# A change to a kernel

A Trainium2 kernel in raw Bass. Each change is traced through the code before it is run; then its result is given, and at the end why.

## The inputs

From the reference program:

~~~python
D_MODEL = 1024
BATCH = 1
SEQ = 256
DEPTH = 2
DEC_BATCH = 8
DEC_SEQ = 1
PAST_LEN = 2048
PAGE_SIZE = 128
HEAD_SIZE = 64
N_HEADS = D_MODEL // HEAD_SIZE
DECAY_LORA = 64
AAA_LORA = 64
GATE_LORA = 128
CONV_WIDTH = 31
D_FF = ((8 * D_MODEL // 3 + 127) // 128) * 128
N_EXPERTS = 8
TOP_K = 2
D_FF_EXPERT = D_FF // 2
N_RWKV = (DEPTH + 1) // 2
N_CONV = DEPTH // 2
RMS_EPS = 1e-6
LN_EPS = 1e-5
GN_EPS = 64e-5
kernel_name = "rwkv7_conformer_conv_hybrid_adaln_step"
~~~

The reference program's inputs, by name, type and shape:

~~~text
x_prompt: float32 [1, 256, 1024]
x_sample: float32 [8, 1, 1024]
state_wkv: float32 [1, 8, 16, 64, 64]
state_shift: float32 [1, 8, 1024]
state_conv: float32 [1, 8, 30, 1024]
c_prompt: float32 [1, 1024]
c_sample: float32 [8, 1024]
ada_w: float32 [2, 1024, 6144]
ada_b: float32 [2, 6144]
norm_mix_g: float32 [2, 1024]
norm_ffn_g: float32 [2, 1024]
rw_mu: float32 [1, 6, 1024]
rw_wr: float32 [1, 1024, 1024]
rw_wk: float32 [1, 1024, 1024]
rw_wv: float32 [1, 1024, 1024]
rw_wo: float32 [1, 1024, 1024]
rw_w0: float32 [1, 1024]
rw_w1: float32 [1, 1024, 64]
rw_w2: float32 [1, 64, 1024]
rw_a0: float32 [1, 1024]
rw_a1: float32 [1, 1024, 64]
rw_a2: float32 [1, 64, 1024]
rw_g1: float32 [1, 1024, 128]
rw_g2: float32 [1, 128, 1024]
rw_kk: float32 [1, 1024]
rw_ka: float32 [1, 1024]
rw_rk: float32 [1, 16, 64]
rw_lnx_g: float32 [1, 1024]
rw_lnx_b: float32 [1, 1024]
cv_pw1_w: float32 [1, 1024, 2048]
cv_pw1_b: float32 [1, 2048]
cv_dw_w: float32 [1, 31, 1024]
cv_dw_b: float32 [1, 1024]
cv_ln_g: float32 [1, 1024]
cv_ln_b: float32 [1, 1024]
cv_pw2_w: float32 [1, 1024, 1024]
cv_pw2_b: float32 [1, 1024]
ffn_w1: float32 [1, 1024, 2816]
ffn_w3: float32 [1, 1024, 2816]
ffn_w2: float32 [1, 2816, 1024]
moe_router_w: float32 [1, 1024, 8]
moe_router_b: float32 [1, 8]
moe_w1: float32 [1, 8, 1024, 1408]
moe_w3: float32 [1, 8, 1024, 1408]
moe_w2: float32 [1, 8, 1408, 1024]
final_g: float32 [1024]
final_ada_w: float32 [1024, 2048]
final_ada_b: float32 [2048]
~~~

## The kernel

This version passes the check below. Parts that the changes do not touch are left out, as marked.

~~~python
from contextlib import ExitStack
import concourse.bass as bass
from concourse import mybir
F32 = mybir.dt.float32
I32 = mybir.dt.int32
ALU = mybir.AluOpType
ACT = mybir.ActivationFunctionType
AX = mybir.AxisListType.X
D = 1024
NB = D // 128
SEQ = 256
NS = 8
T = SEQ + NS
NC = 1 + NS
C = 64
NCH = SEQ // C
CW = 31
TAPS = 18
NG = 1
NV = 6
NF = 22
NE = 8
FE = 11
CAP = 96
NJ = NE + (2 * T) // CAP
BIG = 4096.0
RMS_EPS, LN_EPS, GN_EPS = 1e-6, 1e-5, 64e-5
DECAY = -0.6065306597126334
PCOL, _n = {}, 0
for _name, _w in (("ada_b", 112), ("norm_mix_g", 16), ("norm_ffn_g", 16), ("mu", 48), ("w0", 8), ("a0", 8),
                  ("kk", 8), ("ka", 8), ("rk", 8), ("lnx_g", 8), ("lnx_b", 8), ("pw1_b", 16), ("dw_b", 8),
                  ("ln_g", 8), ("ln_b", 8), ("pw2_b", 8), ("final_g", 8), ("dw", NB * CW)):
    PCOL[_name] = _n
    _n += _w
NPAR = _n
SLOT = 2048
MSLOT = 3 * D
# ... lines 38 to 51 left out
def build(nc, io):
    ctx = ExitStack()
    with ctx:
        arena = ctx.enter_context(nc.sbuf_tensor("arena", [128, 53184], F32))
        top = [0]
        def at(off, *shape):
            n = 1
            for s in shape:
                n *= s
            v = arena[:, off:off + n]
            if len(shape) == 2:
                v = v.rearrange("p (a b) -> p a b", a=shape[0])
            if len(shape) == 3:
                v = v.rearrange("p (a b c) -> p a b c", a=shape[0], b=shape[1])
            return v
        def keep(*shape):
            n = 1
            for s in shape:
                n *= s
            v = at(top[0], *shape)
            top[0] += n
            return v
# ... lines 74 to 77 left out
        ident = keep(128)
# ... lines 79 to 98 left out
        id64 = keep(C)
# ... lines 100 to 139 left out
        ring2 = [at(base + SLOT * n, SLOT) for n in range(12)]
        r2e = base + 12 * SLOT
        ff = at(r2e, NF, T)
        cvb = r2e + NF * T
        upad = at(cvb, NB, SEQ + CW - 1)
        zz = at(cvb + NB * (SEQ + CW - 1), NB, T)
        cbuf = at(cvb + NB * (SEQ + CW - 1) + 2112, NB * NS, CW)
        cprd = at(cvb + NB * (SEQ + CW - 1) + 2112 + NB * NS * CW, NB * NS, CW)
        gtap = at(cvb + NB * (SEQ + CW - 1) + 2112 + 2 * NB * NS * CW, 2, SEQ)
        glf = at(cvb, 2, T)
        gl = at(r2e, 2, T)
        NDG = (NF * T - 2 * T) // 128
        diag = at(r2e + 2 * T, NDG, 128)
        ring3 = [at(base + MSLOT * n, MSLOT) for n in range(FE)]
        mo = base + FE * MSLOT
        htm = at(mo, 3, D)
        he = at(mo + 3072, FE, CAP)
        sel = at(mo + 3072 + 1056, 3, CAP)
        selg = at(mo + 3072 + 1056 + 288, 3, CAP)
# ... lines 159 to 182 left out
        jobi = ctx.enter_context(nc.sbuf_tensor("jobi", [1, 8], I32))
        bank = [ctx.enter_context(nc.psum_tensor(f"bank{n}", [128, 512], F32)) for n in range(8)]
        SEMS = """czero slots consts masks c_in csil par_in x_in lora_in shift_in conv_in router_in ada_mm ada_row ada_tr ada_ev
            square norm_sum norm_root hmul hadd hsamp hscaled xx xi kk_sq rk_prod p1_ready expc zeros e_P e_PT
            e_M32 e_M64 e_U1 e_NT e_QBT e_QKT e_U2 e_U3 e_T4 e_U4 e_T5 e_U5 e_U6 e_P2 e_P2T e_P4 e_P4T e_P8
            e_Btm e_Ktm e_Vtm e_W e_W2 e_X e_SA e_Y e_S0 s_in s_out s_terms s_read s_fold heads_ready
            gn_square gn_sum gn_root gn_rstd gn_mid gn_out ff_up ff_h x_new glu_gate glu_mm conv_done tap
            tap_g tapped_g diag conv_mm conv_ev ln_mean ln_centered ln_square ln_root ln_scaled z_ready logits
            tokmajor tok_ev ranks_in ranked sel selg gath xe_ev w13 sil hev job y_ev sel_t selt_ev scat
            scat_ev curr curg x_job diff ediff joblist y_out shift_o wkv_o conv_o shb_ready table dve_chain
            pool_chain""".split()
        sems = {name: ctx.enter_context(nc.semaphore(name)) for name in SEMS}
        S = sems.__getitem__
        slot_in = [ctx.enter_context(nc.semaphore(f"slot_in{n}")) for n in range(12)]
        mslot_in = [ctx.enter_context(nc.semaphore(f"mslot_in{n}")) for n in range(FE)]
        cfull = [ctx.enter_context(nc.semaphore(f"chunk_bank_full{n}")) for n in range(4)]
        pfull = [ctx.enter_context(nc.semaphore(f"out_bank_full{n}")) for n in range(2)]
        pfree = [ctx.enter_context(nc.semaphore(f"out_bank_free{n}")) for n in range(2)]
        def wait(eng, name, val):
            if not (isinstance(val, int) and val <= 0):
                eng.wait_ge(sems[name], val)
        plan, n_first = plan_stream()
        piece_of, occupant, used = {}, {}, [0] * 12
        before = []
        for key, w, s in plan:
# ... lines 208 to 211 left out
            piece_of[key] = (ring[s][:, 0:w], s, 16 * used[s])
        def pc(name, b, n=1):
            o = PCOL[name] + b
            return par[:, o:o + n]
        HEAD = """M MT X- q NT P2 P2T q SA- q QBT U2 P4 P4T q Y- S- QKT U3
            P8 sample_a Btm U4 Ktm Vtm q T4 q W q sample_b U5 sample_a q T5 q W2 q U6 sample_b""".split()
        STEPS, half, n_sa, n_sb = [], 2 * 6, 0, 0
        def ada_half():
            nonlocal half
            STEPS.append(("ada" if half % 2 else "half", half // 2, half % 2))
            half += 1
# ... lines 223 to 242 left out
        GORD = [st_[1:] for st_ in STEPS if st_[0] == "prod"]
        GK = {key: k for k, key in enumerate(GORD)}
        LAST = {"M": "P", "MT": "M64", "S": "S0"}
        def gbank(c, nm):
            k = GK[c, nm]
            return bank[2 + k % 4], k % 4, k // 4 + 1
        def gfree(c, nm):
            k = GK[c, nm] - 4
            if k < 0:
                return None
            c, nm = GORD[k]
            return "e_" + LAST.get(nm, nm), c + 1 + (nm == "S")
        PORD = []
# ... lines 256 to 259 left out
        PK = {key: k for k, key in enumerate(PORD)}
        def pbank(key):
            k = PK[key]
            return bank[k % 2], k % 2, k // 2 + 1
        def pwait_full(eng, key):
            eng.wait_ge(pfull[pbank(key)[1]], pbank(key)[2])
        def pwait_taken(eng, key):
            eng.wait_ge(pfree[pbank(key)[1]], pbank(key)[2])
        def consumed(eng, key):
# ... lines 269 to 273 left out
            elif kind in ("wo", "pw2"):
                pwait_full(eng, (kind, 2 * n + 1))
            elif kind == "g2":
                pwait_full(eng, ("g2", NB - 1))
            elif kind == "up":
                eng.wait_ge(S("ff_up"), n + 1)
            elif kind == "pw1":
                eng.wait_ge(S("glu_mm"), n + 1)
            elif kind == "down":
                pwait_full(eng, ("down", n // 2))
        DIAGS = sorted({CW * m for m in range(NB - NV)} | {q for q in range(NDG, CW * (NB - NV), NDG)})
        TAPS_V = []
        for n in range(NG, NV, 2):
            TAPS_V += [(n + q, w) for w in range(CW) for q in range(min(2, NV - n))]
        TAP_AT = {t: k for k, t in enumerate(TAPS_V)}
        SCAT = (6, 2, 3, 7)
        TOK = [(t * (T // 3), (t + 1) * (T // 3)) for t in range(3)]
        block = ctx.enter_context(nc.Block())
        @block.sync
        def _(sp):
# ... lines 294 to 324 left out
            def stream(expert, j):
                for f in range(FE):
                    sp.wait_ge(S("job"), (j - 1) * FE + f + 1)
                    sp.dma_start(ring3[f], io["moe"][bass.ds(expert * FE + f, 1), :, :]
                                 .rearrange("a p n -> (a p) n")).then_inc(mslot_in[f], 16)
# ... lines 330 to 347 left out
        def _(pe):
            def arrived(key):
                dst, s, v = piece_of[key]
                pe.wait_ge(slot_in[s], v)
                return dst
            def pstart(key):
                b, i, u = pbank(key)
                if u > 1:
                    pe.wait_ge(pfree[i], u - 1)
                return b
            def pdone(key, ins):
                ins.then_inc(pfull[pbank(key)[1]], 1)
            def folded(m):
                pe.wait_ge(S("ada_row"), m + 1)
                wait(pe, "ada_ev", m)
                for j in range(4):
                    o = (m % 2) * 4 * NC + j * NC
                    for g in range(4):
                        c = j * 128 + 32 * g
                        ins = pe.matmul(bank[7][32 * g:32 * g + 32, o:o + NC], arow[:, m % 2, c:c + 32], fold,
                                        start=True, stop=True)
                ins.then_inc(S("ada_tr"), 1)
            def ada(n, halves=range(2)):
                if n < 28:
                    wait(pe, "ada_row", n)
                    for p in halves:
                        w = arrived(("ada", 2 * n + p)).rearrange("p (k c) -> p k c", k=4)
                        for g in range(4):
                            ins = pe.matmul(bank[6][32 * g:32 * g + 32, :], csil[:, 4 * p + g, :], w[:, g, :],
                                            start=(p == 0), stop=(p == 1))
                        ins.then_inc(S("ada_mm"), 1)
                if n and n != 4 and 1 in halves:
                    folded(n - 1)
            sums = [0]
            def channel_sum(src, ready, blocks=range(NB), b=bank[7]):
                for z, k in enumerate(blocks):
                    ready(k)
                    ins = pe.matmul(b[:, 128:128 + T], ones, src[:, k, :], start=(z == 0), stop=(z == NB - 1))
                ins.then_inc(S("norm_sum"), 1)
            def squares(i):
                return lambda k: pe.wait_ge(S("square"), NB * (i - 1) + k + 1)
            def modulated(i):
                def ready(k):
                    pe.wait_ge(S("hadd"), NB * (i - 1) + k + 1)
                    if k == 0:
                        pe.wait_ge(S("hsamp"), i)
                return ready
            def dense(nm, keyf, rhs, blocks=range(NB), ready=None):
                for n in blocks:
                    b = pstart((nm, n))
                    w = arrived(keyf(n // 2)).rearrange("p (o k c) -> p o k c", o=2, k=NB)
                    for k in range(NB):
                        if ready and n == 0:
                            ready(k)
                        ins = pe.matmul(b[:, 0:T], w[:, n % 2, k, :], rhs(k), start=(k == 0), stop=(k == NB - 1))
                    pdone((nm, n), ins)
            def heads_sum(nm, src):
                for n in range(NB):
                    b = pstart((nm, n))
                    pdone((nm, n), pe.matmul(b[:, 0:T], bdones, src[:, n, :], start=True, stop=True))
# ... lines 408 to 444 left out
            NEED = {
# ... lines 446 to 449 left out
            def tiles(c, nm):
                i = c % 2
                a, b, k, r = (v[:, :, C * c:C * c + C] for v in (btt, att, ktt, rt))
                return {
                    "M": [(a, b)], "MT": [(b, a)], "NT": [(k, a)], "QBT": [(b, r)], "QKT": [(k, r)],
                    "P2": [(pt_, p_)], "P2T": [(p_, pt_)], "U2": [(pp_, uu[i])], "P4": [(ppt, pp_)],
                    "P4T": [(pp_, ppt)], "U3": [(p4_, uu[i])], "P8": [(p4t, p4_)], "U4": [(pp_, uu[i])],
                    "W": [(m32, tt_)], "U5": [(ww_, uu[i])], "W2": [(m64, tt_)], "U6": [(ww_, uu[i])],
                    "X": [(a, s0st), (nt[i], vtm[i])], "SA": [(uu[i], xst)],
                    "Y": [(s0st, r), (sast, qbt[i]), (vtm[i], qkt[i])], "S": [(btm[i], sast), (ktm[i], vtm[i])]}[nm]
            def turned(c, nm):
                b, k, v = (v[:, :, C * c:C * c + C] for v in (att, ktt, vt))
                return {"Btm": b, "Ktm": k, "Vtm": v, "T4": uu[c % 2], "T5": uu[c % 2]}.get(nm)
# ... lines 463 to 522 left out
            def hidden(nm, keyf, count, taken, full, ready):
                for n in range(count):
                    b, b2 = pstart((nm, n)), bank[4 + n % 2]
                    wait(pe, taken, n - 1)
                    w = arrived(keyf(n)).rearrange("p (o k c) -> p o k c", o=2, k=NB)
                    for k in range(NB):
                        if n == 0:
                            ready(k)
                        ins = pe.matmul(b[:, 0:T], w[:, 0, k, :], h[:, k, 1:T + 1], start=(k == 0), stop=(k == NB - 1))
                    pdone((nm, n), ins)
                    for k in range(NB):
                        ins = pe.matmul(b2[:, 0:T], w[:, 1, k, :], h[:, k, 1:T + 1], start=(k == 0), stop=(k == NB - 1))
                    ins.then_inc(S(full), 1)
            hidden("up", lambda n: ("up", n), NF, "ff_h", "ff_up", modulated(2))
            for n in range(NB):
                b = pstart(("down", n))
                for hh in range(2):
                    w = arrived(("down", 2 * n + hh)).rearrange("p (k c) -> p k c", k=FE)
                    for k in range(FE):
                        if n == 0:
                            pe.wait_ge(S("ff_h"), FE * hh + k + 1)
                        ins = pe.matmul(b[:, 0:T], w[:, k, :], ff[:, FE * hh + k, :], start=(hh == 0 and k == 0),
                                        stop=(hh == 1 and k == FE - 1))
                pdone(("down", n), ins)
            channel_sum(scr, squares(3))
            hidden("pw1", lambda n: ("pw1", n), NB, "glu_gate", "glu_mm", modulated(3))
            for m in range(NB - NV):
                pwait_taken(pe, ("pw1", NV + m))
                for w in range(CW):
                    q = CW * m + w
                    if w == 0 or q in DIAGS:
                        pe.wait_ge(S("diag"), sum(d <= q for d in DIAGS))
                    ins = pe.matmul(bank[2 + m][:, 0:SEQ], diag[:, q % NDG, :], upad[:, NV + m, w:w + SEQ],
                                    start=(w == 0), stop=(w == CW - 1))
                ins.then_inc(S("conv_mm"), 1)
            pe.wait_ge(S("conv_done"), 1)
            def convolved(k):
                if k < NG:
                    pe.wait_ge(S("tap_g"), (k + 1) * CW)
                elif k < NV:
                    pe.wait_ge(S("tap"), TAP_AT[k, CW - 1] + 1)
                else:
                    pe.wait_ge(S("conv_ev"), k - NV + 1)
            channel_sum(zz, convolved, list(range(NG, NV - 2)) + list(range(NV, NB)) + list(range(NG)) + [NV - 2, NV - 1])
            channel_sum(scr, lambda k: pe.wait_ge(S("ln_square"), k + 1))
            dense("pw2", lambda m: ("pw2", m), lambda k: zz[:, k, :], ready=lambda k: pe.wait_ge(S("z_ready"), k + 1))
            channel_sum(scr, squares(4))
            pe.wait_ge(S("router_in"), 32)
            ready = modulated(4)
            pwait_taken(pe, ("pw2", NB - 1))
            pwait_taken(pe, ("pw2", NB - 2))
            for t, (a, b_) in enumerate(TOK):
# ... lines 575 to 579 left out
                ins = pe.matmul(o, ones[0:1, 0:b_ - a], rbr[0:1, :], start=False, stop=True)
            ins.then_inc(S("logits"), 1)
            for t, (a, b_) in enumerate(TOK):
                for g in range(2):
                    q = 2 * t + g
                    wait(pe, "tok_ev", q - 1)
                    for j in range(4):
                        ins = pe.transpose(bank[2 + q % 2][0:b_ - a, 128 * j:128 * j + 128],
# ... lines 588 to 600 left out
            def gather(j):
                pe.wait_ge(S("sel"), j + 1)
                for g in range(2):
                    for q in range(4):
                        for t, (a, b_) in enumerate(TOK):
                            for c in range(0, 128, 64):
                                d = 128 * (4 * g + q) + c
                                ins = pe.matmul(bank[4 + g][c:c + 64, CAP * q:CAP * q + CAP],
                                                htm[0:b_ - a, t, d:d + 64], sel[0:b_ - a, t, :],
                                                start=(t == 0), stop=(t == 2))
                    ins.then_inc(S("gath"), 1)
            def down(j, f):
                pe.wait_ge(S("hev"), j * FE + f + 1)
                if f == 0:
                    wait(pe, "scat_ev", j * NB)
                for o in range(2):
                    ins = pe.matmul(bank[2 + o][0:CAP, :], he[:, f, :],
                                    ring3[f][:, 2 * D + 512 * o:2 * D + 512 * o + 512], start=(f == 0),
                                    stop=(f == FE - 1))
                ins.then_inc(S("job"), 1)
            def job(j):
# ... lines 622 to 637 left out
                pe.wait_ge(S("selg"), j + 1)
                wait(pe, "scat_ev", j * NB)
                for t, (a, b_) in enumerate(TOK):
                    ins = pe.transpose(bank[7][0:CAP, a:b_], selg[0:b_ - a, t, :], ident[0:b_ - a, 0:b_ - a])
# ... lines 642 to 644 left out
                for n in range(NB):
                    if n >= 4:
                        pe.wait_ge(S("scat_ev"), j * NB + n - 3)
                    pe.matmul(bank[SCAT[n % 4]][:, 0:T], yout[0:CAP, 128 * n:128 * n + 128], selt[0:CAP, :],
                              start=True, stop=True).then_inc(S("scat"), 1)
            gather(0)
            job(0)
# ... lines 652 to 660 left out
        def _(act):
            A = act.activation
            def taken(key, ins):
                ins.then_inc(pfree[pbank(key)[1]], 1)
            def pcopy(key, out, func=ACT.Copy, rows=128, cols=T, **kw):
                pwait_full(act, key)
                b = pbank(key)[0]
                taken(key, A(out, b[0:rows, 0:cols], func, **kw))
            def ada(n):
                if n >= 28:
                    return
                act.wait_ge(S("ada_mm"), 2 * n + 2)
                wait(act, "ada_tr", n - 1)
                A(arow[:, n % 2, :], bank[6][:, :], ACT.Copy).then_inc(S("ada_row"), 1)
            def norm(i, sums, shift, dst, after=None):
                if i == 5:
                    act.wait_ge(S("x_new"), 1)
                square(after)
                root(i, sums)
                shifted(i, shift, dst)
            tables = [0]
            def table(func):
                wait(act, "table", tables[0])
                tables[0] += 1
                A(tset[:, 1:2], tset[:, 0:1], func).then_inc(S("table"), 1)
            def square(after):
                table(ACT.Sqrt)
                for k in range(NB):
                    if after:
                        pwait_taken(act, (after, k))
                    A(scr[:, k, :], x[:, k, :], ACT.Square).then_inc(S("square"), 1)
            def root(i, sums):
                act.wait_ge(S("norm_sum"), sums)
                A(rtmp, bank[5 if i == 1 else 7][:, 128:128 + T], ACT.Sqrt, bias=eps[:, 0:1], scale=1.0 / D)\
                    .then_inc(S("norm_root"), 1)
            def shifted(i, shift, dst):
                for k in range(NB):
                    act.wait_ge(S("hmul"), (i - 1) * NB + k + 1)
                    A(dst(k)[:, 0:SEQ], dst(k)[:, 0:SEQ], ACT.Identity, bias=mod[:, shift + k, 0:1])\
                        .then_inc(S("hadd"), 1)
# ... lines 701 to 746 left out
            COPY = {"P2": pp_, "P2T": ppt, "P4": p4_, "P4T": p4t, "P8": pp_, "Btm": btm, "Ktm": ktm, "Vtm": vtm,
                    "T4": tt_, "T5": tt_, "W": ww_, "W2": ww_, "X": xst, "SA": sast}
            for step in STEPS:
# ... lines 750 to 758 left out
                elif step[0] == "prod":
                    _, c, nm = step
                    if nm in COPY or nm == "Y":
# ... lines 762 to 764 left out
                        dst = dst[c % 2] if isinstance(dst, list) else dst
                        A(dst[:, :, :], b.rearrange("p (a b) -> p a b", a=NB), ACT.Copy).then_inc(S("e_" + nm), 1)
            act.wait_ge(S("e_S0"), NCH + 1)
            act.dma_start(io["wkv_out"], s0st[:, :, :]).then_inc(S("wkv_o"), 16)
# ... lines 769 to 772 left out
            act.wait_ge(S("gn_sum"), 1)
            A(gsd[0:16, :], bank[6][0:16, 0:T], ACT.Sqrt, bias=eps[0:16, 1:2], scale=1.0 / C).then_inc(S("gn_root"), 1)
            norm(2, 2, 24, hk, "wo")
            for n in range(NF):
                wait(act, "ff_h", n - 1)
                pcopy(("up", n), glf[:, n % 2, :], ACT.Silu)
            norm(3, 3, 48, hk, "down")
            for n in range(NB):
                act.wait_ge(S("glu_mm"), n + 1)
                if n >= 2:
                    pwait_taken(act, ("pw1", n - 2))
                A(gl[:, n % 2, :], bank[4 + n % 2][:, 0:T], ACT.Sigmoid, bias=pc("pw1_b", NB + n))\
                    .then_inc(S("glu_gate"), 1)
            pwait_taken(act, ("pw1", NB - 1))
            act.dma_start(io["convp"], upad[:, :, SEQ:SEQ + CW - 1]).then_inc(S("conv_o"), 16)
            act.dma_start(io["convs"], cbuf[:, :, 1:CW]).then_inc(S("conv_o"), 16)
            table(ACT.Sqrt)
            for m in range(NB - NV):
                act.wait_ge(S("conv_mm"), m + 1)
                A(zz[:, NV + m, 0:SEQ], bank[2 + m][:, 0:SEQ], ACT.Identity, bias=pc("dw_b", NV + m))\
                    .then_inc(S("conv_ev"), 1)
            act.wait_ge(S("norm_sum"), 4)
            A(rtmp, bank[7][:, 128:128 + T], ACT.Copy, scale=1.0 / D).then_inc(S("ln_mean"), 1)
            for n in range(NB):
                act.wait_ge(S("ln_centered"), n + 1)
                A(scr[:, n, :], zz[:, n, :], ACT.Square).then_inc(S("ln_square"), 1)
            act.wait_ge(S("norm_sum"), 5)
            A(rtmp, bank[7][:, 128:128 + T], ACT.Sqrt, bias=eps[:, 2:3], scale=1.0 / D).then_inc(S("ln_root"), 1)
            for n in range(NB):
                act.wait_ge(S("ln_scaled"), n + 1)
                A(zz[:, n, :], zz[:, n, :], ACT.Silu, bias=pc("ln_b", n), scale=pc("ln_g", n))\
                    .then_inc(S("z_ready"), 1)
            norm(4, 6, 72, hk, "pw2")
            act.wait_ge(S("conv_o"), 32)
# ... lines 807 to 814 left out
            def gathered(j):
                for g in range(2):
                    act.wait_ge(S("gath"), j * 2 + g + 1)
                    A(h[:, 4 * g:4 * g + 4, 0:CAP], bank[4 + g][:, 0:4 * CAP].rearrange("p (a b) -> p a b", a=4),
                      ACT.Copy).then_inc(S("xe_ev"), 1)
            def job(j):
                for f in range(FE):
# ... lines 822 to 824 left out
                    else:
                        wait(act, "hev", j * FE + f - 1)
                    A(silm[:, f % 2, :], bank[f % 2][:, 0:CAP], ACT.Silu).then_inc(S("sil"), 1)
                act.wait_ge(S("job"), (j + 1) * FE)
                wait(act, "scat", j * NB)
                for o in range(2):
                    A(yout[0:CAP, 512 * o:512 * o + 512], bank[2 + o][0:CAP, :], ACT.Copy).then_inc(S("y_ev"), 1)
                gathered(j + 1)
                act.wait_ge(S("sel_t"), j + 1)
                A(selt[0:CAP, :], bank[7][0:CAP, 0:T], ACT.Copy).then_inc(S("selt_ev"), 1)
            gathered(0)
            job(0)
# ... lines 837 to 845 left out
        def _(dve):
            chain = [0]
            def link(ins):
                chain[0] += 1
                ins.then_inc(S("dve_chain"), 1)
                dve.wait_ge(S("dve_chain"), chain[0])
            TT, TS, STT = dve.tensor_tensor, dve.tensor_scalar, dve.scalar_tensor_tensor
            def bc(v, n):
                return v.unsqueeze(2).to_broadcast([v.shape[0], v.shape[1], n])
            def mid(v, n):
                return v.unsqueeze(1).to_broadcast([v.shape[0], n, v.shape[1]])
            def ada(n):
                if n:
                    m = n - 1
                    dve.wait_ge(S("ada_tr"), m + 1)
                    o = (m % 2) * 4 * NC
                    TT(mod[:, 4 * m:4 * m + 4, :], bank[7][:, o:o + 4 * NC].rearrange("p (a b) -> p a b", a=4),
                       bc(adab[:, 4 * m:4 * m + 4], NC), ALU.add).then_inc(S("ada_ev"), 1)
            adab = par[:, PCOL["ada_b"]:PCOL["ada_b"] + 112]
            def norm(i, shift, scale, g, dst, wide):
                dve.wait_ge(S("ada_ev"), 4 if i == 1 else 28)
                link(STT(gain[:, :, :], mod[:, scale:scale + NB, :], 1.0, bc(g, NC), ALU.add, ALU.mult))
                link(TT(smt[:, 0, :, :], x[:, :, SEQ:T], gain[:, :, 1:NC], ALU.mult))
# ... lines 869 to 871 left out
                for k in range(NB):
# ... lines 873 to 877 left out
                    if k == 1:
                        dve.wait_ge(S("hscaled"), i)
                        TT(wide, smt[:, 1, :, :], mod[:, shift:shift + NB, 1:NC], ALU.add).then_inc(S("hsamp"), 1)
            def residual(b, n, gate, done, bias=None):
                g0, gs = mod[:, gate + n, 0:1], mod[:, gate + n, 1:NC]
                if bias is None:
                    STT(x[:, n, 0:SEQ], b[:, 0:SEQ], g0, x[:, n, 0:SEQ], ALU.mult, ALU.add)
                    link(TT(smt[:, 0, n, :], b[:, SEQ:T], gs, ALU.mult))
                else:
                    TS(scr[:, n, 0:SEQ], b[:, 0:SEQ], bias, g0, ALU.add, ALU.mult)
                    link(STT(smt[:, 0, n, :], b[:, SEQ:T], bias, gs, ALU.add, ALU.mult))
                    TT(x[:, n, 0:SEQ], scr[:, n, 0:SEQ], x[:, n, 0:SEQ], ALU.add)
                done(TT(x[:, n, SEQ:T], smt[:, 0, n, :], x[:, n, SEQ:T], ALU.add))
            def taken(key):
                return lambda ins: ins.then_inc(pfree[pbank(key)[1]], 1)
# ... lines 893 to 912 left out
            def mixture(q, m, after):
                if after:
                    pwait_full(dve, after)
                for k in range(NB):
                    ins = STT(xi[q % 2][:, k, :], xx[:, k, :], pc("mu", m * NB + k), h[:, k, 1:T + 1],
                              ALU.mult, ALU.add)
                ins.then_inc(S("xi"), 1)
# ... lines 920 to 949 left out
            link(TT(tmp[:, :, :], rt[:, :, :], ktt[:, :, :], ALU.mult))
            TT(tmp[:, :, :], tmp[:, :, :], bc(pc("rk", 0, NB), T), ALU.mult).then_inc(S("rk_prod"), 1)
            dve.wait_ge(S("expc"), 3)
            for k, v in enumerate((rt, ex, ktt, None, btt, att)):
# ... lines 954 to 968 left out
            MASK = {"M": [(p_, m_p, "P")], "MT": [(pt_, m_pt, "PT"), (m32, m_32t, "M32"), (m64, m_64t, "M64")],
                    "NT": [(nt, m_su, "NT")], "QBT": [(qbt, m_iu, "QBT")], "QKT": [(qkt, m_iu, "QKT")]}
            for step in STEPS:
# ... lines 972 to 981 left out
                elif step[0] == "prod":
# ... lines 983 to 985 left out
                    if nm in MASK:
# ... lines 987 to 990 left out
                        if nm == "MT":
                            dve.wait_ge(S("e_PT"), c + 1)
                            TT(uu[c % 2][:, :, :], pt_[:, :, :], mid(id64, NB), ALU.add).then_inc(S("e_U1"), 1)
                    elif nm[0] == "U":
                        dve.wait_ge(S("e_U" + str(int(nm[1]) - 1)), c + 1)
# ... lines 996 to 1029 left out
            def x_done():
                dve.tensor_copy(eps[:, 3:4], x[:, NB - 1, T - 1:T]).then_inc(S("x_new"), 1)
# ... lines 1032 to 1045 left out
            dve.wait_ge(S("wkv_o"), 16)
            dve.memset(upad[:, :, 0:CW - 1], 0.0)
            dve.wait_ge(S("conv_in"), 16)
            dwp = par[:, PCOL["dw"]:PCOL["dw"] + NB * CW].rearrange("p (n w) -> p n w", n=NB)
            taps = TAPS_V
            done = [0]
            def convolve(upto):
                for k in range(done[0], upto):
                    n, w = taps[k]
                    if w == 0:
                        pwait_taken(dve, ("pw1", n))
                        ins = TS(zz[:, n, 0:SEQ], upad[:, n, 0:SEQ], dwp[:, n, 0:1], pc("dw_b", n), ALU.mult, ALU.add)
                    else:
                        dve.wait_ge(S("tap"), TAP_AT[n, w - 1] + 1)
                        ins = STT(zz[:, n, 0:SEQ], upad[:, n, w:w + SEQ], dwp[:, n, w:w + 1], zz[:, n, 0:SEQ],
                                  ALU.mult, ALU.add)
                    ins.then_inc(S("tap"), 1)
                done[0] = upto
            for n in range(NB):
                dve.wait_ge(S("glu_gate"), n + 1)
                pwait_full(dve, ("pw1", n))
                b = pbank(("pw1", n))[0]
                STT(upad[:, n, CW - 1:CW - 1 + SEQ], b[:, 0:SEQ], pc("pw1_b", n), gl[:, n % 2, 0:SEQ], ALU.add, ALU.mult)
                taken(("pw1", n))(STT(cbuf[:, n * NS:(n + 1) * NS, CW - 1], b[:, SEQ:T], pc("pw1_b", n),
                                      gl[:, n % 2, SEQ:T], ALU.add, ALU.mult))
                there = [k for k, (m, w) in enumerate(taps) if m > n] + [len(taps)]
                convolve(max(done[0], min(there[0], TAPS * (n - NG + 1))))
            pwait_taken(dve, ("pw1", NB - 1))
            link(TT(cprd.rearrange("p (n b) w -> p n b w", n=NB), cbuf.rearrange("p (n b) w -> p n b w", n=NB),
                    dwp.unsqueeze(2).to_broadcast([128, NB, NS, CW]), ALU.mult))
            link(dve.tensor_reduce(smt[:, 0, :, :].rearrange("p a b -> p (a b)"), cprd[:, :, :], AX, ALU.add))
            TT(zz[:, :, SEQ:T], smt[:, 0, :, :], bc(pc("dw_b", 0, NB), NS), ALU.add).then_inc(S("conv_done"), 1)
            convolve(len(taps))
            dve.wait_ge(S("ln_mean"), 1)
            dve.wait_ge(S("conv_done"), 1)
            dve.wait_ge(S("tap"), len(taps))
            dve.wait_ge(S("conv_ev"), NB - NV)
            dve.wait_ge(S("tap_g"), NG * CW)
            for n in range(NB):
                TT(zz[:, n, :], zz[:, n, :], rtmp, ALU.subtract).then_inc(S("ln_centered"), 1)
            dve.wait_ge(S("ln_root"), 1)
            dve.wait_ge(S("ln_centered"), NB)
            link(dve.reciprocal(rstd, rtmp))
            for n in range(NB):
                TT(zz[:, n, :], zz[:, n, :], rstd, ALU.mult).then_inc(S("ln_scaled"), 1)
            for n in range(NB):
                pwait_full(dve, ("pw2", n))
                residual(pbank(("pw2", n))[0], n, 64, taken(("pw2", n)), bias=pc("pw2_b", n))
            pwait_taken(dve, ("pw2", NB - 1))
            pwait_taken(dve, ("pw2", NB - 2))
            norm(4, 72, 80, pc("norm_ffn_g", NB, NB), lambda k: h[:, k, 1:T + 1], h[:, :, SEQ + 1:T + 1])
            link(dve.memset(lg[:, :, :], 0.0))
            dve.wait_ge(S("logits"), 1)
            b0 = bank[0][:, 0:48].rearrange("p (t e) -> p t e", t=3)
            link(dve.tensor_copy(lg[0:T // 3, :, :], b0[0:T // 3, :, 0:NE]))
            def best(src, m, oh):
                link(dve.tensor_reduce(m, src[:, :, :], AX, ALU.max))
                link(TT(sc1[:, :, :], src[:, :, :], bc(m, NE), ALU.is_equal))
                link(TT(sc1[:, :, :], sc1[:, :, :], mid(iota_e, 3), ALU.mult))
                link(dve.tensor_reduce(cur[:, 0:3], sc1[:, :, :], AX, ALU.max))
                link(TT(oh[:, :, :], sc1[:, :, :], bc(cur[:, 0:3], NE), ALU.is_equal))
# ... lines 1107 to 1120 left out
            def pick(j):
                dve.tensor_copy(cur[:, 0:3].unsqueeze(2), jr[:, :, bass.ds(j, 1)]).then_inc(S("curr"), 1)
                dve.wait_ge(S("curr"), j + 1)
                for t in range(3):
                    ins = TS(sel[:, t, :], iota_c, cur[:, t:t + 1], None, ALU.is_equal)
                ins.then_inc(S("sel"), 1)
# ... lines 1127 to 1153 left out
            def job(j):
                dve.tensor_copy(cur[:, 3:6].unsqueeze(2), jg[:, :, bass.ds(j, 1)]).then_inc(S("curg"), 1)
                dve.wait_ge(S("curg"), j + 1)
                wait(dve, "sel_t", j)
                for t in range(3):
                    ins = TS(selg[:, t, :], iota_c, cur[:, t:t + 1], cur[:, 3 + t:4 + t], ALU.is_equal, ALU.mult)
# ... lines 1160 to 1184 left out
        def _(pool):
            chain = [0]
            def link(ins):
                chain[0] += 1
                ins.then_inc(S("pool_chain"), 1)
                pool.wait_ge(S("pool_chain"), chain[0])
            AS = pool.affine_select
            def where(out, src, base_, step, cm, op=ALU.is_ge, fill=0.0):
                pat = [[step, out.shape[1]]] if isinstance(step, int) else step
                link(AS(out=out, in_=src, compare_op=op, fill=fill, base=base_, pattern=pat, channel_multiplier=cm))
# ... lines 1195 to 1232 left out
            pool.iota(eidx, pattern=[[0, 2], [1, NE]], base=0, channel_multiplier=0,
                      allow_small_or_imprecise_dtypes=True).then_inc(S("masks"), 1)
            pool.wait_ge(S("masks"), 1)
            pool.wait_ge(S("zeros"), 1)
            TTp = pool.tensor_tensor
            def vec(k, hp):
                return smp[:, k * NB + hp, :].unsqueeze(2).to_broadcast([128, NS, C])
            def load(hp):
                if hp >= 2:
                    pool.wait_ge(S("s_out"), 16 * (hp - 1))
                pool.dma_start(sst[hp % 2][:, :, :], io["state"][hp]).then_inc(S("s_in"), 16)
            def terms(hp):
                s = sst[hp % 2]
                pool.wait_ge(S("s_in"), 16 * (hp + 1))
                if hp:
                    pwait_full(pool, ("smp", 3 * hp - 1))
                TTp(sq1[:, :, :], s[:, :, :], vec(4, hp), ALU.mult).then_inc(S("s_terms"), 1)
                TTp(sq2[:, :, :], id64.unsqueeze(1).to_broadcast([128, NS, C]), vec(3, hp), ALU.mult)\
                    .then_inc(S("s_terms"), 1)
# ... lines 1252 to 1262 left out
            for step in STEPS:
                if step[0] == "sample_a":
# ... lines 1265 to 1275 left out
                    if hp:
                        pool.wait_ge(S("s_fold"), hp)
                    TTp(sq3[:, :, :], s[:, :, :], vec(0, hp), ALU.mult).then_inc(S("s_read"), 1)
                    pool.dma_start(io["state_out"][hp], s[:, :, :]).then_inc(S("s_out"), 16)
                    if hp + 1 < NB:
                        terms(hp + 1)
            pwait_full(pool, ("down", NB - 1))
            pdw = par[:, PCOL["dw"]:PCOL["dw"] + NB * CW]
            for q, end in zip(DIAGS, DIAGS[1:] + [CW * (NB - NV)]):
                for a, e in ((q, min(end, q - q % NDG + NDG)), (q - q % NDG + NDG, end)):
                    if a < e:
                        if a >= NDG:
                            pool.wait_ge(S("conv_mm"), (e - 1 - NDG) // CW + 1)
                        n = e - a
                        ins = TTp(diag[:, a % NDG:a % NDG + n, :], ident.unsqueeze(1).to_broadcast([128, n, 128]),
                                  pdw[:, NV * CW + a:NV * CW + e].unsqueeze(2).to_broadcast([128, n, 128]), ALU.mult)
                ins.then_inc(S("diag"), 1)
                if q == DIAGS[0]:
                    for n in range(NG):
                        pwait_taken(pool, ("pw1", n))
                        for w in range(CW):
                            k = n * CW + w
                            if k >= 2:
                                pool.wait_ge(S("tap_g"), k - 1)
                            pool.tensor_scalar(gtap[:, k % 2, :], upad[:, n, w:w + SEQ], pc("dw", k),
                                               pc("dw_b", n) if w == 0 else 0.0, ALU.mult, ALU.add)\
                                .then_inc(S("tapped_g"), 1)
                            pool.wait_ge(S("tapped_g"), k + 1)
                            z = zz[:, n, 0:SEQ]
                            if w == 0:
                                ins = pool.tensor_copy(z, gtap[:, k % 2, :])
                            else:
                                pool.wait_ge(S("tap_g"), k)
                                ins = TTp(z, z, gtap[:, k % 2, :], ALU.add)
                            ins.then_inc(S("tap_g"), 1)
            pwait_full(pool, ("pw2", 0))
            pool.iota(iota_c, pattern=[[1, CAP]], base=0, channel_multiplier=0, allow_small_or_imprecise_dtypes=True)\
                .then_inc(S("slots"), 1)
def _blocks(w):
    k, n = w.shape
    return w.reshape(k // 128, 128, n // 128, 128).transpose(2, 1, 0, 3)
def _rows(v):
    return v.reshape(-1, 128).T
def _cols(w):
    n = w.shape[1] // 512
    return w.reshape(2, 4, 128, n, 512).transpose(3, 0, 2, 1, 4).reshape(2 * n, 128, 4 * 512)
# ... lines 1322 to 1330 left out
    both = lambda u, v: np.concatenate([_blocks(u).reshape(-1, 128, u.shape[0]), _blocks(v).reshape(-1, 128, v.shape[0])], 2)
# ... lines 1332 to 1343 left out
    dw = f["cv_dw_w"][0].reshape(CW, NB, 128).transpose(2, 1, 0).reshape(128, NB * CW)
# ... lines 1345 to 1354 left out
_OUTS = {"y": (128, NB, T), "shift_out": (128, NB, NC), "wkv_out": (128, NB, C), "state_out": (NB, 128, NS, C),
         "convp": (128, NB, CW - 1), "convs": (128, NB * NS, CW - 1)}
def kernel(**inputs):
# ... lines 1358 to 1362 left out
    io = {k: nc.dram_tensor("in_" + k, a.shape, mybir.dt.from_np(a.dtype), kind="ExternalInput").ap()
          for k, a in arrays.items()}
    io.update({k: nc.dram_tensor("out_" + k, s, F32, kind="ExternalOutput").ap() for k, s in _OUTS.items()})
# ... lines 1366 to 1377 left out
~~~

## The check

Each version is built for the chip and then run in the instruction-level simulator with its race detector on. The run must end, and the outputs must be finite and agree with the reference within bounds. A version can fail by a data race, a semaphore race, a deadlock, NaN or inf, wrong values, a read of memory that it has not written, or a refusal by the build. The simulator fills memory that was never written with NaN and refuses most reads of bytes that still belong to an earlier tile.

## Change 1, to the kernel above

~~~diff
--- before.py
+++ after.py
@@ -15,9 +15,8 @@
 C = 64
 NCH = SEQ // C
 CW = 31
-TAPS = 18
-NG = 1
-NV = 6
+TAPS = 15
+NV = 5
 NF = 22
 NE = 8
 FE = 11
@@ -145,11 +144,12 @@
         zz = at(cvb + NB * (SEQ + CW - 1), NB, T)
         cbuf = at(cvb + NB * (SEQ + CW - 1) + 2112, NB * NS, CW)
         cprd = at(cvb + NB * (SEQ + CW - 1) + 2112 + NB * NS * CW, NB * NS, CW)
-        gtap = at(cvb + NB * (SEQ + CW - 1) + 2112 + 2 * NB * NS * CW, 2, SEQ)
+        zodd = at(cvb + NB * (SEQ + CW - 1) + 2112 + 2 * NB * NS * CW, SEQ)
+        zr = at(cvb + NB * (SEQ + CW - 1) + 2112 + 2 * NB * NS * CW + SEQ, 2, 2, SEQ)
         glf = at(cvb, 2, T)
         gl = at(r2e, 2, T)
-        NDG = (NF * T - 2 * T) // 128
-        diag = at(r2e + 2 * T, NDG, 128)
+        NDG = (NF * T - 2 * T) // C
+        diag = at(r2e + 2 * T, NDG, C)
         ring3 = [at(base + MSLOT * n, MSLOT) for n in range(FE)]
         mo = base + FE * MSLOT
         htm = at(mo, 3, D)
@@ -187,7 +187,7 @@
             e_M32 e_M64 e_U1 e_NT e_QBT e_QKT e_U2 e_U3 e_T4 e_U4 e_T5 e_U5 e_U6 e_P2 e_P2T e_P4 e_P4T e_P8
             e_Btm e_Ktm e_Vtm e_W e_W2 e_X e_SA e_Y e_S0 s_in s_out s_terms s_read s_fold heads_ready
             gn_square gn_sum gn_root gn_rstd gn_mid gn_out ff_up ff_h x_new glu_gate glu_mm conv_done tap
-            tap_g tapped_g diag conv_mm conv_ev ln_mean ln_centered ln_square ln_root ln_scaled z_ready logits
+            diag conv_mm conv_rot conv_fold conv_ev ln_mean ln_centered ln_square ln_root ln_scaled z_ready logits
             tokmajor tok_ev ranks_in ranked sel selg gath xe_ev w13 sil hev job y_ev sel_t selt_ev scat
             scat_ev curr curg x_job diff ediff joblist y_out shift_o wkv_o conv_o shb_ready table dve_chain
             pool_chain""".split()
@@ -282,9 +282,9 @@
             elif kind == "down":
                 pwait_full(eng, ("down", n // 2))
         DIAGS = sorted({CW * m for m in range(NB - NV)} | {q for q in range(NDG, CW * (NB - NV), NDG)})
-        TAPS_V = []
-        for n in range(NG, NV, 2):
-            TAPS_V += [(n + q, w) for w in range(CW) for q in range(min(2, NV - n))]
+        TAPS_V = [(0, w) for w in range(CW + 1)]
+        for n in range(1, NV, 2):
+            TAPS_V += [(n + q, w) for w in range(CW) for q in range(2)]
         TAP_AT = {t: k for k, t in enumerate(TAPS_V)}
         SCAT = (6, 2, 3, 7)
         TOK = [(t * (T // 3), (t + 1) * (T // 3)) for t in range(3)]
@@ -546,24 +546,44 @@
                 pdone(("down", n), ins)
             channel_sum(scr, squares(3))
             hidden("pw1", lambda n: ("pw1", n), NB, "glu_gate", "glu_mm", modulated(3))
-            for m in range(NB - NV):
+            def taps(m):
+                if m >= 2:
+                    pe.wait_ge(S("conv_rot"), 2 * (m - 1))
                 pwait_taken(pe, ("pw1", NV + m))
-                for w in range(CW):
-                    q = CW * m + w
-                    if w == 0 or q in DIAGS:
-                        pe.wait_ge(S("diag"), sum(d <= q for d in DIAGS))
-                    ins = pe.matmul(bank[2 + m][:, 0:SEQ], diag[:, q % NDG, :], upad[:, NV + m, w:w + SEQ],
-                                    start=(w == 0), stop=(w == CW - 1))
+                done = set()
+                for w in range(0, CW, 2):
+                    for s, r in ((0, 0), (1, 1), (1, 0), (0, 1)):
+                        if w + s == CW:
+                            continue
+                        q = CW * m + w + s
+                        need = sum(d <= q for d in DIAGS)
+                        if need not in done:
+                            pe.wait_ge(S("diag"), need)
+                            done.add(need)
+                        p = slice(64 * r, 64 * r + 64)
+                        ins = pe.matmul(bank[2 + 4 * (m % 2) + r][64 * s:64 * s + 64, 0:SEQ], diag[p, q % NDG, :],
+                                        upad[p, NV + m, w + s:w + s + SEQ], start=(w == 0), stop=(w + s >= CW - 2))
                 ins.then_inc(S("conv_mm"), 1)
+            def fold_taps(m):
+                pe.wait_ge(S("conv_rot"), 2 * (m + 1))
+                pe.wait_ge(S("glu_gate"), NB)
+                wait(pe, "conv_ev", m - 1)
+                for r in range(2):
+                    ins = pe.matmul(bank[4 + m % 2][64 * r:64 * r + 64, 0:SEQ], id64, zr[:, m % 2, r, :],
+                                    start=True, stop=True)
+                ins.then_inc(S("conv_fold"), 1)
+            taps(0)
+            for m in range(1, NB - NV):
+                taps(m)
+                fold_taps(m - 1)
+            fold_taps(NB - NV - 1)
             pe.wait_ge(S("conv_done"), 1)
             def convolved(k):
-                if k < NG:
-                    pe.wait_ge(S("tap_g"), (k + 1) * CW)
-                elif k < NV:
-                    pe.wait_ge(S("tap"), TAP_AT[k, CW - 1] + 1)
+                if k < NV:
+                    pe.wait_ge(S("tap"), TAP_AT[k, CW - 1 if k else CW] + 1)
                 else:
                     pe.wait_ge(S("conv_ev"), k - NV + 1)
-            channel_sum(zz, convolved, list(range(NG, NV - 2)) + list(range(NV, NB)) + list(range(NG)) + [NV - 2, NV - 1])
+            channel_sum(zz, convolved, [0, 1, 2] + list(range(NV, NB)) + [3, 4])
             channel_sum(scr, lambda k: pe.wait_ge(S("ln_square"), k + 1))
             dense("pw2", lambda m: ("pw2", m), lambda k: zz[:, k, :], ready=lambda k: pe.wait_ge(S("z_ready"), k + 1))
             channel_sum(scr, squares(4))
@@ -787,10 +807,21 @@
             act.dma_start(io["convp"], upad[:, :, SEQ:SEQ + CW - 1]).then_inc(S("conv_o"), 16)
             act.dma_start(io["convs"], cbuf[:, :, 1:CW]).then_inc(S("conv_o"), 16)
             table(ACT.Sqrt)
-            for m in range(NB - NV):
+            def rotated(m):
                 act.wait_ge(S("conv_mm"), m + 1)
-                A(zz[:, NV + m, 0:SEQ], bank[2 + m][:, 0:SEQ], ACT.Identity, bias=pc("dw_b", NV + m))\
+                wait(act, "conv_fold", m - 1)
+                for r in range(2):
+                    A(zr[:, m % 2, r, :], bank[2 + 4 * (m % 2) + r][:, 0:SEQ], ACT.Copy)\
+                        .then_inc(S("conv_rot"), 1)
+            def block_out(m):
+                act.wait_ge(S("conv_fold"), m + 1)
+                A(zz[:, NV + m, 0:SEQ], bank[4 + m % 2][:, 0:SEQ], ACT.Identity, bias=pc("dw_b", NV + m))\
                     .then_inc(S("conv_ev"), 1)
+            rotated(0)
+            for m in range(1, NB - NV):
+                rotated(m)
+                block_out(m - 1)
+            block_out(NB - NV - 1)
             act.wait_ge(S("norm_sum"), 4)
             A(rtmp, bank[7][:, 128:128 + T], ACT.Copy, scale=1.0 / D).then_inc(S("ln_mean"), 1)
             for n in range(NB):
@@ -1052,13 +1083,18 @@
             def convolve(upto):
                 for k in range(done[0], upto):
                     n, w = taps[k]
+                    z = zodd if n == 0 and w % 2 else zz[:, n, 0:SEQ]
                     if w == 0:
                         pwait_taken(dve, ("pw1", n))
-                        ins = TS(zz[:, n, 0:SEQ], upad[:, n, 0:SEQ], dwp[:, n, 0:1], pc("dw_b", n), ALU.mult, ALU.add)
+                        ins = TS(z, upad[:, n, 0:SEQ], dwp[:, n, 0:1], pc("dw_b", n), ALU.mult, ALU.add)
+                    elif n == 0 and w == 1:
+                        ins = TS(z, upad[:, n, 1:1 + SEQ], dwp[:, n, 1:2], None, ALU.mult)
+                    elif n == 0 and w == CW:
+                        dve.wait_ge(S("tap"), TAP_AT[n, w - 1] + 1)
+                        ins = TT(zz[:, n, 0:SEQ], zz[:, n, 0:SEQ], zodd, ALU.add)
                     else:
-                        dve.wait_ge(S("tap"), TAP_AT[n, w - 1] + 1)
-                        ins = STT(zz[:, n, 0:SEQ], upad[:, n, w:w + SEQ], dwp[:, n, w:w + 1], zz[:, n, 0:SEQ],
-                                  ALU.mult, ALU.add)
+                        dve.wait_ge(S("tap"), TAP_AT[n, w - (1 if n else 2)] + 1)
+                        ins = STT(z, upad[:, n, w:w + SEQ], dwp[:, n, w:w + 1], z, ALU.mult, ALU.add)
                     ins.then_inc(S("tap"), 1)
                 done[0] = upto
             for n in range(NB):
@@ -1069,7 +1105,7 @@
                 taken(("pw1", n))(STT(cbuf[:, n * NS:(n + 1) * NS, CW - 1], b[:, SEQ:T], pc("pw1_b", n),
                                       gl[:, n % 2, SEQ:T], ALU.add, ALU.mult))
                 there = [k for k, (m, w) in enumerate(taps) if m > n] + [len(taps)]
-                convolve(max(done[0], min(there[0], TAPS * (n - NG + 1))))
+                convolve(max(done[0], min(there[0], TAPS * (n + 1))))
             pwait_taken(dve, ("pw1", NB - 1))
             link(TT(cprd.rearrange("p (n b) w -> p n b w", n=NB), cbuf.rearrange("p (n b) w -> p n b w", n=NB),
                     dwp.unsqueeze(2).to_broadcast([128, NB, NS, CW]), ALU.mult))
@@ -1080,7 +1116,6 @@
             dve.wait_ge(S("conv_done"), 1)
             dve.wait_ge(S("tap"), len(taps))
             dve.wait_ge(S("conv_ev"), NB - NV)
-            dve.wait_ge(S("tap_g"), NG * CW)
             for n in range(NB):
                 TT(zz[:, n, :], zz[:, n, :], rtmp, ALU.subtract).then_inc(S("ln_centered"), 1)
             dve.wait_ge(S("ln_root"), 1)
@@ -1287,27 +1322,9 @@
                         if a >= NDG:
                             pool.wait_ge(S("conv_mm"), (e - 1 - NDG) // CW + 1)
                         n = e - a
-                        ins = TTp(diag[:, a % NDG:a % NDG + n, :], ident.unsqueeze(1).to_broadcast([128, n, 128]),
-                                  pdw[:, NV * CW + a:NV * CW + e].unsqueeze(2).to_broadcast([128, n, 128]), ALU.mult)
+                        ins = TTp(diag[:, a % NDG:a % NDG + n, :], id64.unsqueeze(1).to_broadcast([128, n, C]),
+                                  pdw[:, NV * CW + a:NV * CW + e].unsqueeze(2).to_broadcast([128, n, C]), ALU.mult)
                 ins.then_inc(S("diag"), 1)
-                if q == DIAGS[0]:
-                    for n in range(NG):
-                        pwait_taken(pool, ("pw1", n))
-                        for w in range(CW):
-                            k = n * CW + w
-                            if k >= 2:
-                                pool.wait_ge(S("tap_g"), k - 1)
-                            pool.tensor_scalar(gtap[:, k % 2, :], upad[:, n, w:w + SEQ], pc("dw", k),
-                                               pc("dw_b", n) if w == 0 else 0.0, ALU.mult, ALU.add)\
-                                .then_inc(S("tapped_g"), 1)
-                            pool.wait_ge(S("tapped_g"), k + 1)
-                            z = zz[:, n, 0:SEQ]
-                            if w == 0:
-                                ins = pool.tensor_copy(z, gtap[:, k % 2, :])
-                            else:
-                                pool.wait_ge(S("tap_g"), k)
-                                ins = TTp(z, z, gtap[:, k % 2, :], ALU.add)
-                            ins.then_inc(S("tap_g"), 1)
             pwait_full(pool, ("pw2", 0))
             pool.iota(iota_c, pattern=[[1, CAP]], base=0, channel_multiplier=0, allow_small_or_imprecise_dtypes=True)\
                 .then_inc(S("slots"), 1)
~~~

### Trace

1. Hunks in order.
   - Constants: TAPS 15, NV 5, NG removed.
   - Arena: `gtap` becomes `zodd` (256 columns) and `zr` (2,2,256); `diag` becomes NDG matrices 64 wide.
   - Semaphores: `tap_g`, `tapped_g` out; `conv_rot`, `conv_fold` in.
   - `TAPS_V`: block 0 gets 32 entries, then blocks (1,2) and (3,4).
   - PE: `taps`, `fold_taps`, `convolved` and the channel order; banks 2, 3, 6, 7 and 4, 5.
   - ACT: `rotated`, `block_out`.
   - DVE: block 0 uses two accumulators; pacing; one wait removed.
   - Pool: 64-wide diagonals; tap loop removed.

2. Names. NG appeared in `TAPS_V`, `convolved`, the channel list, the pacing, the `tap_g` wait and the Pool loop; each is rewritten or gone. The same holds for `tap_g` and `tapped_g` on the printed lines. `zodd` is first written at tap (0,1) and read at (0,3); `zr` is written by `rotated` before `fold_taps` reads it.

3. Space. NDG = (5808-528)//64 = 82, so `diag` ends at r2e+528+5248 = r2e+5776, below cvb = r2e+5808. After cvb: 2288+2112+3968 = 8368; `zodd` ends at 8624, `zr` at 9648, where `gtap` ended at 8880. Relative to `base` the end is 24576+5808+9648 = 40032. The arena is 53184, but `base` is set in omitted lines, so the total cannot be formed; growth is 3 KiB a partition. Earlier or later tenants of the 768 new columns are also partly unseen. The later `iota_c` on Pool waits for `("pw2", 0)` full, which follows all convolution reads.

4. Diagonal schedule. DIAGS = [0,31,62,82]. Pool builds (0,31), (31,62), (62,82), (82,93). Only the last has a >= 82: it rewrites slots 0..10 after `conv_mm` >= (92-82)//31+1 = 1. Those slots held taps 0..10 of m=0, finished by then. PE reaches `conv_mm` 1 needing only diag 1, so no cycle. `pdw` runs from 155 to 248 = 8*31. On PE, m=0 needs 1 throughout (q up to 30), m=1 needs 2, and m=2 needs 3, then 4 at q=82 (w=20). Does the order q, q+1, q+1, q skip a wait? `done` only skips a value already waited for. Each needed value is awaited before its first use.

5. Tap arithmetic. `id64` added across all 128 partitions to `pt_` via `mid(id64, NB)` implies a 64-wide identity in each half; its construction is omitted. Then `diag[p, q, :]` with rows 64r..64r+63 maps channel 64r+j to output j. Bank r receives even taps on partitions 0-63 and odd taps on 64-127. At w=0 all four matmuls start; stop falls at 28+1=29 for odd and 30 for even taps. At w=30 s=1 is skipped, so 31 taps in all. `upad` slice ends at 30+256=286, its exact width. The fold with K=128 and M=64 sums both halves into partitions 64r..64r+63, so each channel gets all its taps once. ACT adds `dw_b` once.

6. Do row tiles collide in PSUM? The Trainium skill's PSUM page says different row tiles may not write one bank at once, while column tiles may. Bank index contains r, so each bank sees one row tile and two column tiles at partitions 0 and 64. Zero regions are bank by quadrant, so s=1's start leaves s=0 alone. The final increment is on (s=0, r=1); the TensorE page states that matmuls complete in program order, so it covers all four groups.

7. Bank reuse. PE order: taps0 (2,3), taps1 (6,7), fold0 (4), taps2 (2,3), fold1 (5), fold2 (4). ACT order: rot0, rot1, out0, rot2, out1, out2.
   - taps2 waits `conv_rot` >= 2, so rot0 has read banks 2 and 3.
   - fold0 waits `conv_rot` 2 and `glu_gate` 8, so Sigmoid is through with 4 and 5.
   - fold1 waits 4; fold2 waits 6 and `conv_ev` 1, so out0 has read bank 4.
   - rot2 waits `conv_fold` 1 before rewriting `zr` slot 0.
   
   Bank 7 held norm 3's sum: its ACT read increments `norm_root`, and the printed chain `hmul`, `hadd` leads to PE's `modulated(3)`; the omitted norm lines hold the middle link. Bank 6's GroupNorm read likewise precedes wo and everything after. Channel sum into bank 7 comes after `conv_rot` 4, when rot1 has drained it. Every rewrite has a wait carrying its last reader.

8. Could PE and ACT wait in a ring? rot0 needs taps0; fold0 needs rot0; taps2 needs rot0; rot2 needs taps2 and fold0; out1 needs fold1, which needs rot1; fold2 needs rot2 and out0. ACT places out0 before rot2, with fold0 before taps2 on PE. ACT's preceding `pwait_taken(act, ("pw1", NB - 1))` depends on DVE, whose loop needs only pw1 results and `glu_gate`. The order unwinds.

9. DVE taps. Indices: block 0 at 0..31, blocks 1 and 2 at 32..93, blocks 3 and 4 at 94..155.
   - w=0 writes `zz` with bias; w=1 writes `zodd` by one multiply with a `None` second scalar, the form `pick` already uses.
   - w=2 waits tap 1; w=3 waits tap 2, the write of `zodd`.
   - w=30 waits tap 29. w=31 evaluates z to `zodd`, but the branch `w == CW` is reached first: it waits tap 31 and adds `zodd` to `zz`. The last `zodd` write is index 29.
   - (1,1) at 34 waits index 32, count 33; (4,30) at 155 waits 154.
   
   The sum for block 0 covers 16 even and 15 odd taps. Operands are [128,256] fp32 in SBUF from partition 0, so no quadrant mismatch.

10. Pacing. n=0: min(32,15)=15; n=1: min(33,30)=30; n=2: min(94,45)=45; n=3: min(95,60)=60; n=7: 120; afterwards 156. Index 32, block 1, runs at n=2, after upad 1 is written; index 33 likewise after upad 2. Each first tap waits for its block's taken count; (0,1) follows that wait. No block is read early.

11. Removed Pool loop. Its waits were pw1 taken, `tap_g` and `tapped_g`; all guarded only its own `gtap`, `upad` and `zz` accesses. Block 0's reader now waits tap 32, and DVE's centering waits tap 156 and `conv_ev` 3. Pool has only the diagonals before `iota_c`. PE's direct `id64` read follows a diag wait, and Pool read `id64` to make diag, so it is ordered.

12. Channel order [0,1,2,5,6,7,3,4] names eight distinct blocks, with start on the first and stop on the eighth. Waits: tap 32, 93, 94; conv_ev 1, 2, 3; tap 155, 156. `conv_done` covers the sample columns.

13. Weighing. No fault follows from the printed lines. The riskiest new access is taps2 and later sums reusing banks 2, 3 and 7 behind ACT's reads; `pe.wait_ge(S("conv_rot"), 2 * (m - 1))` and the fold's `2 * (m + 1)` close it. The residue is the unseen `base` and tenants under the longer `zr`. The forecast is a pass.

Verdict before the run: it passes the check (chance of passing: 83 in 100).

### Result

The version passed the check. It also gave the right result on a Trainium2 chip.

## Why change 1 passed

A near version failed with a data race:

~~~text
PsumBankConflict: PSUM bank conflict (core 0): Activation READ(bank2) and the earlier PE WRITE(bank2) both use PSUM bank 2, partitions 0-31, and nothing orders them: the earlier instruction is PE instruction #3715 and engine Activation is only synchronized with PE instructions through #3702.
Prior Instruction I-5147 :  PE Matmult out=[dt.float32@bank2_set+256:[[512, 64], [1, 256]]] in=[dt.float32@arena_set+44073:[[53184, 64], [1, 256]], dt.float32@arena_set+39439:[[53184, 64], [1, 64]]] start_tensor_calc=False stop_tensor_calc=False tile_size=(64, 64) tile_position=(0, 0) 
[cut]
~~~

From that version to this one:

~~~diff
--- before.py
+++ after.py
@@ -548,5 +548,4 @@
             hidden("pw1", lambda n: ("pw1", n), NB, "glu_gate", "glu_mm", modulated(3))
             def taps(m):
-                o = (m % 2) * SEQ
                 if m >= 2:
                     pe.wait_ge(S("conv_rot"), 2 * (m - 1))
@@ -563,5 +562,5 @@
                             done.add(need)
                         p = slice(64 * r, 64 * r + 64)
-                        ins = pe.matmul(bank[2 + r][64 * s:64 * s + 64, o:o + SEQ], diag[p, q % NDG, :],
+                        ins = pe.matmul(bank[2 + 4 * (m % 2) + r][64 * s:64 * s + 64, 0:SEQ], diag[p, q % NDG, :],
                                         upad[p, NV + m, w + s:w + s + SEQ], start=(w == 0), stop=(w + s >= CW - 2))
                 ins.then_inc(S("conv_mm"), 1)
@@ -813,5 +812,5 @@
                 wait(act, "conv_fold", m - 1)
                 for r in range(2):
-                    A(zr[:, m % 2, r, :], bank[2 + r][:, (m % 2) * SEQ:(m % 2) * SEQ + SEQ], ACT.Copy)\
+                    A(zr[:, m % 2, r, :], bank[2 + 4 * (m % 2) + r][:, 0:SEQ], ACT.Copy)\
                         .then_inc(S("conv_rot"), 1)
             def block_out(m):
~~~

The place most easily broken is PE running a block ahead of ACT. It issues `taps(1)` before `fold_taps(0)`, and nothing makes it wait for `rotated(0)`, because `if m >= 2:` skips `conv_rot` at m=1. What keeps this right is the bank choice, `bank[2 + 4 * (m % 2) + r]`: block 0 fills banks 2 and 3, block 1 fills 6 and 7. Block 2 returns to 2 and 3 only after `conv_rot` reaches 2.

The near version had the same waits but gave odd blocks columns 256 to 511 of banks 2 and 3. Its message names a write at `bank2_set+256`, `tile_position=(0, 0)`, against an Activation read of bank 2, likely `rotated(0)`. The two arena offsets fit m=1, w=6, s=0. That is the thirteenth matmul of `taps(1)`, and 3715 - 3702 = 13, so ACT was synchronized through the end of `taps(0)`.

The deciding rule is in the Trainium skill's PSUM page: two engines collide on a shared bank and 32-partition quadrant even at disjoint columns. The page says a chip raises `PSUM_COLLISION`. The near version on a chip: not run.

The trace in hindsight. The forecast was right. Step 7 decided it by listing "taps0 (2,3), taps1 (6,7)" and checking each return to a bank. Step 13 is incomplete: it credits the `conv_rot` waits, yet the near version kept those and failed; the alternation of banks protects block 1, and no step says so. Step 3 left `base` open. The message's offsets, if the layout is shared, give 11967, so the end is 11967 + 40032 = 51999 of 53184. Steps 3, 5 and 7 leaned on omitted lines for tenants, `id64` and the middle of norm; the pass on simulator and chip settles those doubts for this build.

To carry over. When PE runs one block ahead of ACT through double-buffered PSUM, check that the two buffers are in different banks or quadrants, since separate column halves of one bank still collide.
